# A change to a kernel

A Trainium2 kernel in Tile. Each change is traced through the code before it is run; then its result is given, and at the end why.

## The inputs

From the reference program:

~~~python
D_MODEL = 1024
BATCH = 1
SEQ = 1024
DEPTH = 1
GRID_W = 64
CTX_LEN = 256
D_MIX = D_MODEL
D_SGU = D_MIX // 2
SGU_HEADS = 4
SGU_HEAD_DIM = D_SGU // SGU_HEADS
CHUNK = 128
D_LRU = D_MIX - D_SGU
LRU_HEADS = 8
LRU_HEAD_DIM = D_LRU // LRU_HEADS
CONV_W = 4
CONV_PAD = (1, 2)
RG_C = 8.0
N_EXPERTS = 16
EC_FACTOR = 2
D_EXPERT = 2048
N_MOD = 6
D_IN = 2 * D_SGU + 2 * D_LRU
EPS = 1e-6
kernel_name = "hybrid_sgu_rglru_ecmoe_dit"
_drawn_inputs = setup_inputs
def setup_inputs(seed: int = 0) -> dict:
    key = jax.random.key(seed)
    ks = jax.random.split(key, 32)
    f32 = jnp.float32
    def nrm(k, shape, scale):
        return jax.random.normal(k, shape, f32) * scale
    a0 = jax.random.uniform(ks[20], (DEPTH, 2, D_LRU), f32, 0.9, 0.999)
    p = a0 ** (1.0 / RG_C)
    rg_lam = jnp.log(p) - jnp.log1p(-p)
    return {
        "x": nrm(ks[0], (BATCH, SEQ, D_MODEL), 1.0),
        "c": nrm(ks[1], (BATCH, D_MODEL), 1.0),
        "ctx": nrm(ks[2], (BATCH, CTX_LEN, D_MODEL), 1.0),
        "c_ctx": nrm(ks[3], (D_MODEL,), 1.0),
        "w_mod": nrm(ks[4], (DEPTH, D_MODEL, N_MOD * D_MODEL), 0.5 * D_MODEL ** -0.5),
        "b_mod": nrm(ks[5], (DEPTH, N_MOD * D_MODEL), 0.02),
        "norm1_g": 1.0 + nrm(ks[6], (DEPTH, D_MODEL), 0.02),
        "norm2_g": 1.0 + nrm(ks[7], (DEPTH, D_MODEL), 0.02),
        "w_in": nrm(ks[8], (DEPTH, D_MODEL, D_IN), D_MODEL ** -0.5),
        "sgu_g": 1.0 + nrm(ks[9], (DEPTH, D_SGU), 0.02),
        "sgu_w": nrm(ks[10], (DEPTH, SGU_HEADS, CHUNK, CHUNK), CHUNK ** -0.5),
        "sgu_b": 1.0 + nrm(ks[11], (DEPTH, SGU_HEADS, CHUNK), 0.02),
        "conv_w": nrm(ks[12], (DEPTH, CONV_W, D_LRU), CONV_W ** -0.5),
        "conv_b": nrm(ks[13], (DEPTH, D_LRU), 0.02),
        "rg_wa": nrm(ks[14], (DEPTH, 2, LRU_HEADS, LRU_HEAD_DIM, LRU_HEAD_DIM), LRU_HEAD_DIM ** -0.5),
        "rg_ba": nrm(ks[15], (DEPTH, 2, D_LRU), 0.02),
        "rg_wi": nrm(ks[16], (DEPTH, 2, LRU_HEADS, LRU_HEAD_DIM, LRU_HEAD_DIM), LRU_HEAD_DIM ** -0.5),
        "rg_bi": nrm(ks[17], (DEPTH, 2, D_LRU), 0.02),
        "rg_lam": rg_lam,
        "w_out": nrm(ks[18], (DEPTH, D_MIX, D_MODEL), D_MIX ** -0.5),
        "w_router": nrm(ks[19], (DEPTH, D_MODEL, N_EXPERTS), D_MODEL ** -0.5),
        "w1": nrm(ks[21], (DEPTH, N_EXPERTS, D_MODEL, D_EXPERT), D_MODEL ** -0.5),
        "w3": nrm(ks[22], (DEPTH, N_EXPERTS, D_MODEL, D_EXPERT), D_MODEL ** -0.5),
        "w2": nrm(ks[23], (DEPTH, N_EXPERTS, D_EXPERT, D_MODEL), D_EXPERT ** -0.5),
        "final_g": 1.0 + nrm(ks[24], (D_MODEL,), 0.02),
    }
def setup_inputs(seed=0):
    import zlib
    import numpy as np
    out = dict(_drawn_inputs(seed))
    spreads = {}
    factors = {'norm1_g': 4.958,
     'norm2_g': 8.0,
     'sgu_g': 8.0,
     'sgu_b': 8.0,
     'rg_ba': 8.0,
     'rg_bi': 8.0,
     'final_g': 2.839}
    for name, (base, spread) in spreads.items():
        noise = np.random.default_rng([zlib.crc32(name.encode()), seed]).standard_normal(out[name].shape)
        drawn = base * np.exp(spread * noise) if base else spread * noise
        out[name] = __import__('jax').numpy.asarray(drawn.astype(out[name].dtype))
    for name, factor in factors.items():
        out[name] = (out[name] * factor).astype(out[name].dtype)
    return out
~~~

## The kernel

This version passes the check below. Parts that the changes do not touch are left out, as marked.

~~~python
from contextlib import ExitStack
import concourse.bass as bass
import concourse.tile as tile
from concourse import mybir
from concourse._compat import with_exitstack
F32 = mybir.dt.float32
F32R = mybir.dt.float32r
BF = mybir.dt.bfloat16
I32 = mybir.dt.int32
AF = mybir.ActivationFunctionType
OP = mybir.AluOpType
AX = mybir.AxisListType
S = 1024
D = 1024
CTX = 256
NE = 16
FE = 2048
P = 128
CAP = 128
EPS = 1e-6
RAW = 12
LA = 2
class Two:
    def __init__(self, tiles, n):
        self.tiles, self.n = tiles, n
    def __getitem__(self, ix):
        i = ix[1]
        if isinstance(i, slice):
            h = i.start // self.n
            assert (i.stop - 1) // self.n == h
            i = slice(i.start - h * self.n, i.stop - h * self.n)
        else:
            h, i = divmod(i, self.n)
        return self.tiles[h][(ix[0], i) + tuple(ix[2:])]
@with_exitstack
def hybrid_layer(ctx, tc, x, c, ctxt, c_ctx, w_mod, b_mod, norm1_g, norm2_g, w_in, sgu_g, sgu_w,
# ... lines 37 to 39 left out
    V, A, PE, G = nc.vector, nc.scalar, nc.tensor, nc.gpsimd
    x = x[0]
    ctxt = ctxt[0]
    out = out[0]
    w_mod, w_in, w_out, w_router = w_mod[0], w_in[0], w_out[0], w_router[0]
    w1, w3, w2 = w1[0], w3[0], w2[0]
    con = ctx.enter_context(tc.tile_pool(name="con", bufs=1))
    rawp = ctx.enter_context(tc.tile_pool(name="raw", bufs=RAW))
    psp = ctx.enter_context(tc.tile_pool(name="ps", bufs=8, space=bass.MemoryType.PSUM))
    drp = ctx.enter_context(tc.tile_pool(name="dr", bufs=1, space=bass.MemoryType.DRAM))
    ctx.enter_context(tc.manual_schedule())
    x2d = drp.tile([S, D], F32, name="x2d")
    hx2d = drp.tile([S, D], F32, name="hx2d")
    def bank(shape, name):
        return psp.tile(shape, F32, name=name, tag="bk")
    def raw(shape, dt, name):
        return rawp.tile(shape, dt, name=name, tag="raw")
    def raw2(shape, dt, name):
        n = shape[1] // 2
        return Two([raw([shape[0], n] + shape[2:], dt, name) for _ in range(2)], n)
    units, ready, pieces = [], {}, []
    nsplit, nused = [0], [0]
    def load_next(n=1, queue=nc.sync):
        for _ in range(n):
            which, w, e, u = pieces.pop(0)
            q, h = divmod(u, 2)
            r = 4096 // w.shape[2]
            t = raw([P, 2048], F32, "raw")
            src = w[e, q * P * r:(q + 1) * P * r, :].rearrange("(p k) f -> p (k f)", p=P)
            queue.dma_start(t, src[:, h * 2048:(h + 1) * 2048])
            units.append(((which, e, u), t))
    def plan(which, w, e):
        pieces.extend((which, w, e, u) for u in range(8))
    def load(which, w, e):
        plan(which, w, e)
        while pieces:
            load_next()
    def presplit(n, eng, pool=None):
        while nsplit[0] < min(len(units), n):
            s = units[nsplit[0]][1]
            hi = (pool or sp).tile([P, 2048], F32R, name="hi")
            lo = (pool or sp).tile([P, 2048], F32R, name="lo")
            A.activation(hi, s, AF.Copy)
            eng.tensor_tensor(lo, s, hi, op=OP.subtract)
            ready[nsplit[0]] = (hi, lo)
            nsplit[0] += 1
    def unit(key):
        n = nused[0]
        nused[0] += 1
        assert units[n][0] == key
        presplit(max(n + 1 + LA, min(n + 3 + LA, 8)), V)
        return ready.pop(n)
    plan("1", w1, 0)
    plan("3", w3, 0)
    ph1 = ExitStack()
    wbs, bps, p0s = ExitStack(), ExitStack(), ExitStack()
    wb = wbs.enter_context(tc.tile_pool(name="wb", bufs=2, side="right"))
    bp = bps.enter_context(tc.tile_pool(name="bp", bufs=1, side="right"))
    p0 = p0s.enter_context(tc.tile_pool(name="p0", bufs=1, side="right"))
    prm = p0.tile([72, P], F32, name="prm")
    prm2 = p0.tile([56, P], F32, name="prm2")
# ... lines 101 to 106 left out
    def wblk(n):
        if n // 2 not in wraw:
            t = wb.tile([P, 8, 2 * P], F32, name="wraw")
            col = wcols[n // 2]
            nc.sync.dma_start(t, w_in[:, col:col + 2 * P].rearrange("(k p) f -> p k f", p=P))
            wraw[n // 2] = t
        return wraw[n // 2][:, :, (n % 2) * P:(n % 2 + 1) * P]
    wm0 = {}
    ctx_sb = p0.tile([P, 2, D], F32, name="ctx_sb")
# ... lines 116 to 126 left out
    jp = con.tile([P, P], I32, name="jp")
    G.iota(jp, pattern=[[1, P]], base=0, channel_multiplier=-1)
    ident = con.tile([P, P], F32, name="ident")
    V.tensor_scalar(ident, jp, 0.0, None, op0=OP.is_equal)
    iota_s = con.tile([P, P], F32, name="iota_s")
    G.iota(iota_s, pattern=[[1, P]], base=0, channel_multiplier=0,
           allow_small_or_imprecise_dtypes=True)
    tv = con.tile([P, 8, NE, 2], F32, name="tv")
# ... lines 135 to 144 left out
    ones = con.tile([P, 2], F32, name="ones")
    V.memset(ones, 1.0)
    pos = con.tile([P, 8, NE], F32, name="pos")
    epst = con.tile([P, 1], F32, name="epst")
    V.memset(epst, EPS)
    stat = con.tile([P, 3, 10], F32, name="stat")
    prmT = con.tile([P, P], F32, name="prmT")
    cc = p0.tile([P, 16], F32, name="cc")
    pp = bank([P, P], "pp")
    PE.transpose(pp[:, :16], prm[:16], ident[:16, :16])
    V.tensor_copy(cc, pp[:, :16])
    def rstd(dst, ssq, m, n, gap=lambda: None):
        V.tensor_scalar(m, ssq, 1.0 / n, EPS, op0=OP.mult, op1=OP.add)
        A.activation(dst, m, AF.Ln)
        A.activation(dst, dst, AF.Exp, scale=-0.5)
        gap()
        V.tensor_mul(m, m, dst)
        gap()
        V.tensor_mul(m, m, dst)
        gap()
        V.tensor_scalar(m, m, -0.5, 1.5, op0=OP.mult, op1=OP.add)
        gap()
        V.tensor_mul(dst, dst, m)
    cs = con.tile([P, 8, 2], F32, name="cs")
    sc = p0.tile([P, 16], F32, name="sc")
    A.activation(sc, cc, AF.Exp, scale=-1.0)
    V.tensor_scalar(sc, sc, 1.0, None, op0=OP.add)
# ... lines 172 to 174 left out
    cs4 = p0.tile([P, 8, 4], F32R, name="cs4")
    V.tensor_copy(cs4[:, :, 0:2], cs)
    V.tensor_sub(cs4[:, :, 2:4], cs, cs4[:, :, 0:2])
    mrow = p0.tile([4, 2048], F32, name="mrow")
    junk = p0.tile([P, D], F32, name="junk")
    def row_sq(v, o):
        A.activation(junk, v, AF.Square, accum_out=stat[:, 0, o:o + 1])
    def row_ln(o, n):
        G.tensor_scalar(stat[:, 1, o:o + n], stat[:, 0, o:o + n], 1.0 / D, EPS, op0=OP.mult, op1=OP.add)
        A.activation(stat[:, 2, o:o + n], stat[:, 1, o:o + n], AF.Ln)
        A.activation(stat[:, 2, o:o + n], stat[:, 2, o:o + n], AF.Exp, scale=-0.5)
    def row_nr(o, n):
        m, r = stat[:, 1, o:o + n], stat[:, 2, o:o + n]
        G.tensor_tensor(m, m, r, op=OP.mult)
        G.tensor_tensor(m, m, r, op=OP.mult)
        G.tensor_scalar(m, m, -0.5, 1.5, op0=OP.mult, op1=OP.add)
        G.tensor_tensor(r, r, m, op=OP.mult)
    def row_nrm(v, o):
        V.tensor_scalar(v, v, stat[:, 2, o:o + 1], None, op0=OP.mult)
    lam = prmT[:, 72:80]
    lt = p0.tile([P, 4, 8], F32, name="lt")
    c8 = con.tile([P, 2, 8], F32, name="c8")
# ... lines 197 to 214 left out
    def wsplit(n, eng=V):
        t = wblk(n)
        hi = wb.tile([P, 8, P], F32R, name="wh")
        lo = wb.tile([P, 8, P], F32R, name="wl")
        A.activation(hi, t, AF.Copy)
        eng.tensor_tensor(lo, t, hi, op=OP.subtract)
        return hi, lo
    pm = [bank([4, 512], "pm") for _ in range(4)]
    ctr = []
    def ctx_t(kp):
        p = bank([P, 2, CTX], "tp")
        for j in range(2):
            k = 2 * kp + j
            for t in range(2):
                PE.transpose(p[:, j, t * P:(t + 1) * P], ctx_sb[:, t, k * P:(k + 1) * P], ident)
        ctr.append(p)
    for k in range(8):
        hi = p0.tile([P, 2048], F32R, name="mhi", bufs=2)
        lo = p0.tile([P, 2048], F32R, name="mlo", bufs=2)
        for c0, n_ in (((0, 4),) if k < 7 else ((0, 1), (1, 1), (2, 1), (3, 1))):
            sl = slice(c0 * 512, (c0 + n_) * 512)
            A.activation(hi[:, sl], wm0[k][:, sl], AF.Copy)
# ... lines 237 to 255 left out
    for n in range(4):
        (A.copy if n % 2 else V.tensor_copy)(mrow[:, n * 512:(n + 1) * 512], pm[n])
    w_ = [wsplit(0), wsplit(1, G)]
    pt = bank([P, 16, 4], "pmt")
    for j in range(16):
        PE.transpose(pt[:, j], mrow[:, j * P:(j + 1) * P], ident[:4, :4])
    ctx_t(3)
    modc = con.tile([P, 16, 2], F32, name="modc")
    V.tensor_tensor(modc, pt[:, :, 0:2], prmT[:, 16:32].unsqueeze(2).to_broadcast([P, 16, 2]), op=OP.add)
    V.tensor_tensor(modc, pt[:, :, 2:4], modc, op=OP.add)
    A1 = con.tile([P, 8, 2], F32, name="A1")
    V.scalar_tensor_tensor(A1, modc[:, 8:16, :], 1.0,
# ... lines 268 to 274 left out
    NR = 6
    ring0 = p0.tile([P, NR, 512], F32, name="mt")
    later, nring = [], [0]
    def drain(n):
        while len(later) > n:
            later.pop(0)()
    def modsplit(srcs, k, s, hi, lo):
        w = 512 // len(srcs)
        n = nring[0]
        t = ring0[:, n % NR]
        for j, src in enumerate(srcs):
            d, sc_, sh_ = t[:, j * w:(j + 1) * w], A1[:, k + j, s:s + 1], sh1[:, k + j, s:s + 1]
            if n in (8, 9, 10, 11, 15, 19):
                A.activation(d, src, AF.Identity, bias=sh_, scale=sc_)
            else:
                V.tensor_scalar(d, src, sc_, sh_, op0=OP.mult, op1=OP.add)
        A.activation(hi, t, AF.Copy)
        if n % 4 == 1 and n > 3:
            G.tensor_tensor(lo, t, hi, op=OP.subtract)
        else:
            later.append(lambda: V.tensor_sub(lo, t, hi))
        nring[0] += 1
        drain(1)
    def cm_mm(p, w, act):
        for k in range(8):
            PE.matmul(p, w[0][:, k], act[0][:, k], start=(k == 0), stop=False)
            PE.matmul(p, w[1][:, k], act[0][:, k], start=False, stop=False)
            PE.matmul(p, w[0][:, k], act[1][:, k], start=False, stop=(k == 7))
    XX, XBT, GS, UU = {}, {}, {}, {}
    mcol = con.tile([P, 4, 8], F32, name="mcol")
    todo = [(g, k) for g in (0, 2, 1, 3) for k in range(8)]
    nload, ndone = [0], [0]
    def mod_load():
        n = nload[0]
        if n < len(todo):
            g, k = todo[n]
            nc.sync.dma_start(ring[:, n % 3], w_mod[k * P:(k + 1) * P, (2 + g) * D:(3 + g) * D])
            nload[0] += 1
    def mod_rows(cnt=1):
        for _ in range(cnt):
            n = ndone[0]
            k = todo[n][1]
            macc, row = ring[:, 3], ring[:, n % 3]
            if k == 0:
                V.tensor_scalar(macc, row, cs[:, k, 0:1], None, op0=OP.mult)
            else:
                V.scalar_tensor_tensor(macc, row, cs[:, k, 0:1], macc, op0=OP.mult, op1=OP.add)
            ndone[0] += 1
            mod_load()
    def mod_cols():
        g = todo[ndone[0] - 1][0]
        p = bank([P, 8, 2], "pm")
        for j in range(8):
            PE.matmul(p[:, j], ring[:, 3, j * P:(j + 1) * P], ones, start=True, stop=True)
        V.tensor_tensor(mcol[:, g], p[:, :, 0], prmT[:, 32 + 8 * g:40 + 8 * g], op=OP.add)
    def xx_mm(b, part, w):
        p = bank([P, 512], "px")
        if part == 0:
            p = p[:, :CTX]
        cm_mm(p, w, (hcT, hxT.get(0), hxT.get(1))[part])
        XX[b, part] = p
    xp = [bank([P, 2, CTX], "px")]
    XX[0, 0], XX[1, 0] = xp[0][:, 0], xp[0][:, 1]
    for hf in range(2):
        hxT[hf] = (raw2([P, 8, 512], F32R, "hxh"), raw2([P, 8, 512], F32R, "hxl"))
    tsrc = {}
    def t_step(u):
        if u < 4:
            tsrc[u] = ctr[u]
            return
        hf, k = divmod(u - 4, 8)
        tsrc[u] = bank([P, 512], "tp")
        for t in range(4):
            PE.transpose(tsrc[u][:, t * P:(t + 1) * P], xh[hf][:, t, k * P:(k + 1) * P], ident)
    def m_step(u):
        p = tsrc.pop(u)
        if u < 4:
            modsplit([p[:, 0], p[:, 1]], 2 * u, 1, hcT[0][:, 2 * u:2 * u + 2].rearrange("p a b -> p (a b)"),
                     hcT[1][:, 2 * u:2 * u + 2].rearrange("p a b -> p (a b)"))
        else:
            hf, k = divmod(u - 4, 8)
            modsplit([p], k, 0, hxT[hf][0][:, k], hxT[hf][1][:, k])
# ... lines 357 to 369 left out
    def sq(t):
        row_sq(xh[t // 4][:, t % 4], t)
    def nrm(*ts):
        for t in ts:
            row_nrm(xh[t // 4][:, t % 4], t)
    def ln(o, n):
        row_ln(o, n)
        row_nr(o, n)
    def lam_all():
        pp = bank([P, 56], "pp")
        PE.transpose(pp, prm2, ident[:56, :56])
        V.tensor_copy(prmT[:, 72:], pp)
        lam_consts()
# ... lines 383 to 385 left out
    after = {1: lambda: (sq(2), sq(3), nrm(0, 1)), 2: lambda: ln(2, 2), 3: lambda: nrm(2, 3),
             4: lambda: sq(4), 5: lambda: sq(5), 6: lambda: sq(6), 7: lambda: (sq(7), ln(4, 4)),
             8: lambda: nrm(4), 9: lambda: (nrm(5), lam_all()), 10: lambda: nrm(6), 11: lambda: nrm(7)}
    done = [0, 0]
    def x_steps(*upto):
        for n in range(2):
            while done[n] <= upto[n]:
                x_step(done[n], n)
                done[n] += 1
# ... lines 395 to 404 left out
    pu = ph1.enter_context(tc.tile_pool(name="pu", bufs=1))
    uT = pu.tile([P, 4, S], F32, name="uT")
    hs = raw2([P, 4, S], F32, "hs")
    gts = ExitStack()
    gp = gts.enter_context(tc.tile_pool(name="gp", bufs=1, side="right"))
    gwh = gp.tile([P, 4, P], F32R, name="gwh")
    gwl = gp.tile([P, 4, P], F32R, name="gwl")
    G.memset(gwh.bitcast(F32), 0.0)
    G.memset(gwl.bitcast(F32), 0.0)
    XB = CTX + S
    gwr = {}
    def load_gw(b):
        t = gp.tile([P, 2, 2, 64], F32, name="gwr", bufs=2)
        for ty, src in enumerate((rg_wa, rg_wi)):
            for hh in range(2):
                nc.sync.dma_start(t[hh * 64:(hh + 1) * 64, ty], src[0, :, 2 * b + hh].rearrange("d i j -> i d j"))
        gwr[b] = t
    def conv(b, part):
        p = XX.pop((b, part))
        if part == 0:
            XBT[b] = gp.tile([P, XB], F32, name="xb", bufs=2)
# ... lines 426 to 430 left out
        def cw(j):
            return prmT[:, 104 + 4 * j + b:105 + 4 * j + b]
        A.activation(dst, p, AF.Identity, bias=prmT[:, 120 + b:121 + b], scale=cw(1))
# ... lines 434 to 439 left out
    XS = {}
    def xb_split(b):
        xb = XBT[b]
        xbh = bp.tile([P, XB], F32R, name="xbh", tag="bh")
        xbl = bp.tile([P, XB], F32R, name="xbl", tag="bl")
        A.activation(xbh, xb, AF.Copy)
        V.tensor_sub(xbl, xb, xbh)
        XS[b] = (xbh, xbl)
    def gw_split(b):
        gr_ = gwr.pop(b)
        for hh in range(2):
            pr_ = slice(hh * 64, (hh + 1) * 64)
            s_ = gr_[pr_].rearrange("p a c j -> p (a c) j")
            A.activation(gwh[pr_, :, pr_], s_, AF.Copy)
            V.tensor_sub(gwl[pr_, :, pr_], s_, gwh[pr_, :, pr_])
    def gates_a(b):
        xb = XBT.pop(b)
        xbh, xbl = XS.pop(b)
        r = gp.tile([P, 2, XB], F32, name="gr")
        i = gp.tile([P, 2, XB], F32, name="gi")
        t = gp.tile([P, 2, XB], F32, name="gt")
        def mm(p, m, s0, n):
            PE.matmul(p, gwh[:, m], xbh[:, s0:s0 + n], start=True, stop=False)
            PE.matmul(p, gwl[:, m], xbh[:, s0:s0 + n], start=False, stop=False)
            PE.matmul(p, gwh[:, m], xbl[:, s0:s0 + n], start=False, stop=True)
# ... lines 465 to 478 left out
        for dr in range(2):
            j = 4 * dr + b
            q = bp.tile([P, XB], F32, name="gq", tag="bh")
# ... lines 482 to 485 left out
    def gates_sqrt(b):
        t = GS[b][2]
        if b < 3:
            gw_split(b + 1)
        A.activation(t[:, 0], t[:, 0], AF.Sqrt)
        if b < 3:
            xb_split(b + 1)
        A.activation(t[:, 1], t[:, 1], AF.Sqrt)
    def gates_b(b):
        r, i, t = GS.pop(b)
        for dr in range(2):
            V.tensor_mul(i[:, dr], i[:, dr], t[:, dr])
            o, a, d = i[:, dr], r[:, dr], i[:, dr]
            if dr:
                o, a, d = o[:, ::-1], a[:, ::-1], d[:, ::-1]
            V.tensor_tensor_scan(o, a, d, 0.0, op0=OP.mult, op1=OP.add)
        V.tensor_add(hs[:, b], i[:, 0, CTX:], i[:, 1, :S])
    def cm_block(n, w):
        UU[n] = [bank([P, 512], "pu") for _ in range(2)]
        for hf in range(2):
            cm_mm(UU[n][hf], w, hxT[hf])
    def u_evac(b):
        p = UU.pop(4 + b)
        for hf in range(2):
            A.activation(uT[:, b, hf * 512:(hf + 1) * 512], p[hf], AF.Copy)
    def load_wv(h):
        t = wb.tile([P, 8, 2 * P], F32, name="wvr", tag="wraw")
        nc.sync.dma_start(t, w_in[:, 512 + h * 256:768 + h * 256].rearrange("(k p) f -> p k f", p=P))
        return t
# ... lines 515 to 564 left out
    pr = ph1.enter_context(tc.tile_pool(name="pr", bufs=1))
    recT = [pr.tile([P, 4, S], F32R, name=n) for n in ("rech", "recl")]
    wvs = ExitStack()
    wvp = wvs.enter_context(tc.tile_pool(name="wvp", bufs=1, side="right"))
    wv = {}
    def split_wv(h, t):
        if h == 0:
            hi = wvp.tile([P, 8, 2 * P], F32R, name="wvh")
            lo = wvp.tile([P, 8, 2 * P], F32R, name="wvl")
# ... lines 574 to 577 left out
        else:
            wv[h] = []
            for k in range(0, 8, 4):
                hi = wb.tile([P, 4, 2 * P], F32R, name="wvh1", tag="wh")
                lo = wb.tile([P, 4, 2 * P], F32R, name="wvl1", tag="wl")
# ... lines 583 to 585 left out
    GG = {}
    def g_gelu(b, hf):
        t = pr.tile([P, 512], F32, name="gg", bufs=2)
        A.activation(t, UU[8 + b][hf], AF.Gelu_apprx_tanh)
        (V if hf else G).tensor_tensor(t, t, hs[:, b, hf * 512:(hf + 1) * 512], op=OP.mult)
        GG[b, hf] = t
    def g_split(b, hf):
        t = GG.pop((b, hf))
        sl = slice(hf * 512, (hf + 1) * 512)
        A.activation(recT[0][:, b, sl], t, AF.Copy)
        V.tensor_sub(recT[1][:, b, sl], t, recT[0][:, b, sl])
    def g_evac(*bs, rows=0):
        hv = [(b, hf) for b in bs for hf in (1, 0)]
        for n, (b, hf) in enumerate(hv):
            if n > 1:
                g_split(*hv[n - 2])
            g_gelu(b, hf)
            mod_rows(rows)
        g_split(*hv[-2])
        g_split(*hv[-1])
    def row_bcast(dst, col):
        for h in range(2):
            p = bank([P, 512], "rb")
            for j in range(4):
                PE.transpose(p[:, j * P:(j + 1) * P],
                             col[:, 4 * h + j:4 * h + j + 1].to_broadcast([P, P]), ident)
            A.activation(dst[h] if isinstance(dst, list) else dst[:, h * 512:(h + 1) * 512], p, AF.Copy)
# ... lines 613 to 615 left out
    g1row = [wvp.tile([P, 512], F32, name=f"g1row{n}") for n in range(2)]
# ... lines 617 to 620 left out
    pv = ph1.enter_context(tc.tile_pool(name="pv", bufs=1))
    vst = pv.tile([P, 3, 32], F32, name="vst")
    PV = {}
    def v_mm(t, h):
        if h == 0:
            PV[t] = bank([P, 512], "pv")
        hi, lo = hxT[t // 4]
        ts = slice((t % 4) * P, (t % 4 + 1) * P)
        o = PV[t][:, h * 256:(h + 1) * 256]
        for k in range(8):
            wh, wl = wv[h][k]
            PE.matmul(o, hi[:, k, ts], wh, start=(k == 0), stop=False)
            PE.matmul(o, hi[:, k, ts], wl, start=False, stop=False)
            PE.matmul(o, lo[:, k, ts], wh, start=False, stop=(k == 7))
    def v_evac(t):
        p = PV.pop(t)
        A.activation(gv[:, t], p, AF.Gelu_apprx_tanh)
        junk = psp.tile([P, 512], F32, name="junk2", tag="bk")
        for h in range(4):
            A.activation(junk[:, h * P:(h + 1) * P], gv[:, t, h * P:(h + 1) * P], AF.Square,
                         accum_out=vst[:, 0, 4 * t + h:4 * t + h + 1])
    def v_norm(h):
        rstd(vst[:, 2, 16 * h:16 * h + 16], vst[:, 0, 16 * h:16 * h + 16], vst[:, 1, 16 * h:16 * h + 16], P)
        for t in range(4 * h, 4 * h + 4):
            g3 = gv[:, t].rearrange("p (h c) -> p h c", h=4)
            V.tensor_tensor(g3, g3, vst[:, 2, 4 * t:4 * t + 4].unsqueeze(2).to_broadcast([P, 4, P]),
                            op=OP.mult)
    SPA = {}
    def spatial_mm(t):
        SPA[t] = p = bank([P, 4, P], "ss")
        for h in range(4):
            PE.matmul(p[:, h], gv[:, t, h * P:(h + 1) * P], wsT[:, h], start=True, stop=True)
    def spatial_ew(t, eng=None):
        p = SPA.pop(t)
        for h in range(4):
            V.scalar_tensor_tensor(gv[:, t, h * P:(h + 1) * P], p[:, h], prmT[:, 124 + h:125 + h],
                                   brow[:, h], op0=OP.mult, op1=OP.add)
        (eng or G).tensor_tensor(uT[:, :, t * P:(t + 1) * P], uT[:, :, t * P:(t + 1) * P],
                        gv[:, t].rearrange("p (h c) -> p h c", h=4), op=OP.mult)
    YH = {}
    def y_split(t):
        yh = pe_.tile([P, 4, P], F32R, name="yh", bufs=2)
        yl = pe_.tile([P, 4, P], F32R, name="yl", bufs=2)
        A.activation(yh, uT[:, :, t * P:(t + 1) * P], AF.Copy)
        (G if t else V).tensor_tensor(yl, uT[:, :, t * P:(t + 1) * P], yh, op=OP.subtract)
        YH[t] = (yh, yl)
    wo = {}
    def load_wo(h):
        return [(k, load_wo2(h, k)) for k in (0, 2)]
    def load_wo2(h, k):
        t = wb.tile([P, 2, D], F32, name="wor", tag="wraw")
        nc.sync.dma_start(t, w_out[h * 512 + k * P:h * 512 + (k + 2) * P].rearrange("(k p) f -> p k f", p=P))
        return t
    def scale_wo(h, ts):
        for k, t in ts:
            for n in range(2):
                v = t[:, :, n * 512:(n + 1) * 512]
                G.tensor_tensor(v, v, g1row[n][:, None, :].to_broadcast([P, 2, 512]), op=OP.mult)
    def split_wo(h, ts):
        wo[h] = (raw2([P, 4, D], F32R, "woh"), raw2([P, 4, D], F32R, "wol"))
        hi, lo = wo[h]
        for k0, t in ts:
            for k in range(2):
                A.activation(hi[:, k0 + k], t[:, k], AF.Copy)
                V.tensor_sub(lo[:, k0 + k], t[:, k], hi[:, k0 + k])
    wsr = wb.tile([P, 4, P], F32, name="wsr", tag="wraw")
# ... lines 687 to 696 left out
    wsT, brow = [pr.tile([P, 512], F32, name="gg", bufs=2).rearrange("p (h q) -> p h q", h=4) for _ in range(2)]
    nc.sync.dma_start(brow.rearrange("p a b -> p (a b)"),
                      bass.AP(tensor=sgu_b.tensor, offset=sgu_b.offset, ap=[[0, P], [1, 512]]))
    p = bank([P, 4, P], "ws")
    for h in range(4):
# ... lines 702 to 730 left out
    split_wo(0, wor0)
    wvs.close()
    wbs.close()
    pes = ExitStack()
    pe_ = pes.enter_context(tc.tile_pool(name="pe", bufs=1, side="right"))
    y_split(0)
# ... lines 737 to 740 left out
    A2 = pe_.tile([P, D], F32, name="A2row")
    SH2 = pe_.tile([P, D], F32, name="SH2row")
    a2c = pe_.tile([P, 8], F32, name="a2c")
    wr = pe_.tile([P, 8, NE], F32, name="wr")
# ... lines 745 to 747 left out
    def x_load(t):
        XR[t] = pe_.tile([P, D], F32, name="xr", bufs=2)
        nc.sync.dma_start(XR[t], x[t * P:(t + 1) * P])
    x_load(0)
    x_load(1)
    load_next(2)
    affs = tv[:, :, :, 1]
    ss = pe_.tile([P, 8, 8], F32, name="ss8")
    groups = ((0,), (1, 2), (3, 4), (5,), (6,), (7,))
    WS, SS = [[pe_.tile([P, 64], F32, name=f"{c_}{i}") for i in range(2)] for c_ in "WS"]
    for w in WS:
        G.memset(w, 0.0)
    WS, SS = [[v_[i % 2][:64 * len(g_)] for i, g_ in enumerate(groups)] for v_ in (WS, SS)]
    tri = pe_.tile([P, P], BF, name="tri")
    V.tensor_scalar(tri, jp, 0.0, None, op0=OP.is_gt)
    oneb = pe_.tile([P, P], BF, name="oneb")
    G.memset(oneb, 1.0)
    pre = [pe_.tile([P, 2, 12, NE], BF, name=f"pre{i}") for i in range(4)]
    for v in pre:
        G.memset(v, 0.0)
    def out_mm(t, h, ks=range(4), ns=(0, 1)):
        ts = slice(t * P, (t + 1) * P)
        if t not in PW:
            PW[t] = [bank([P, 512], "pw") for _ in range(2)]
        yh, yl = (recT[0][:, :, ts], recT[1][:, :, ts]) if h else YH[t]
        pw = PW[t]
        wh, wl = wo[h]
        for k in ks:
# ... lines 776 to 780 left out
            for n in ns:
                PE.matmul(pw[n], yl[:, k], wh[:, k, n * 512:(n + 1) * 512], start=False, stop=en)
    fills = []
    fills2, done2 = [], [0]
    def fill(n=1):
        for _ in range(n):
            if fills and not callable(fills[0]) and done2[0] >= fills[0]:
                fills.pop(0)
            if fills and callable(fills[0]):
                fills.pop(0)()
            if fills2:
                fills2.pop(0)()
                done2[0] += 1
    def wait2():
        fills.append(done2[0] + len(fills2))
    def res_add(t, n):
        xr = XR[t][:, n * 512:(n + 1) * 512]
        V.tensor_add(xr, PW[t][n], xr)
    def qkp(v, q0, nq):
        return v[:, q0 * 256:(q0 + nq) * 256].rearrange("t (q k p) -> t q p k", q=nq, k=2)
    def qpk(v, q0, nq):
        return v[:, q0 * 256:(q0 + nq) * 256].rearrange("t (q p k) -> t q p k", q=nq, k=2)
    def scaled(dst, v, q0, nq):
        G.tensor_tensor(qkp(dst, q0, nq), qpk(v, q0, nq), qpk(A2, q0, nq), op=OP.mult)
    def norm2_a(t):
        xr = XR[t]
        for n in range(2):
            res_add(t, n)
        TM[t] = pe_.tile([P, D], F32, name="tm")
        scaled(TM[t], xr, 0, 4)
        nc.sync.dma_start(x2d[t * P:(t + 1) * P], xr)
        H2[t] = pe_.tile([P, D], F32, name="hx2", bufs=2)
        A.activation(H2[t], xr, AF.Square, accum_out=ss[:, t, 0:1])
    def norm2_b(t):
        hx2 = H2[t]
        tm = TM.pop(t)
        rstd(ss[:, t, 1:2], ss[:, t, 0:1], ss[:, t, 2:3], D, fill)
        fill()
        V.scalar_tensor_tensor(hx2, tm, ss[:, t, 1:2], SH2, op0=OP.mult, op1=OP.add)
        nc.sync.dma_start(hx2d[t * P:(t + 1) * P], hx2)
    HT, PL = {}, {}
    def router_t(t, hs=(0, 1)):
        hx2 = H2[t]
        if t not in HT:
            HT[t] = pe_.tile([P, 8, P], F32, name="hxT2")
        for h in hs:
            p = bank([P, 4, P], "ht")
            for k in range(4):
                PE.transpose(p[:, k], hx2[:, (4 * h + k) * P:(4 * h + k + 1) * P], ident)
            A.activation(HT[t][:, 4 * h:4 * h + 4], p, AF.Copy)
    def router_mm(t):
        hT = HT.pop(t)
        PL[t] = pl = bank([P, NE], "pl")
        for k in range(8):
            PE.matmul(pl, hT[:, k], wr[:, k], start=(k == 0), stop=(k == 7))
    def router_sm(t):
        pl = PL.pop(t)
        V.tensor_reduce(ss[:, t, 4:5], pl, axis=AX.X, op=OP.max, negate=True)
        ex = pe_.tile([P, NE], F32, name="ex", bufs=2)
        A.activation(ex, pl, AF.Exp, bias=ss[:, t, 4:5], accum_out=ss[:, t, 5:6])
        fill()
        V.reciprocal(ss[:, t, 6:7], ss[:, t, 5:6])
        fill()
        V.tensor_scalar(affs[:, t], ex, ss[:, t, 6:7], None, op0=OP.mult)
    def router_w(t):
        pt = bank([NE, P], "pt")
        PE.transpose(pt, affs[:, t], ident)
        i = [t in g_ for g_ in groups].index(True)
        w, st = WS[i], 32 * len(groups[i])
        o = 32 * (t - groups[i][0])
        for h in range(2):
            A.activation(w[o + st * h:o + st * h + NE], pt[:, h * 64:(h + 1) * 64], AF.Copy)
    def bt(n, f):
        nm = "bt" if f is fills else "bt2"
        return pe_.tile([n, CAP], F32, name=nm, bufs=3)
    def q_bitonic(n, v, dst, f=fills):
        h = CAP // 2
        while h:
            o = dst if h == 1 else bt(n, f)
            def step(o=o, v=v, h=h):
                a = v.rearrange("p (n two h) -> p n two h", two=2, h=h)
                b = o.rearrange("p (n two h) -> p n two h", two=2, h=h)
                V.tensor_tensor(b[:, :, 0], a[:, :, 0], a[:, :, 1], op=OP.max)
                V.tensor_tensor(b[:, :, 1], a[:, :, 0], a[:, :, 1], op=OP.min)
            f.append(step)
            v = o
            h //= 2
    def q_sort(i, dst, f=fills):
        s, w = SS[i], WS[i]
        n = s.shape[0] // 2
        for r in range(0, 64, 8):
            f.append(lambda r=r: V.max(s[:, r:r + 8], w))
            if r + 8 < 64:
                f.append(lambda r=r: V.match_replace(w, s[:, r:r + 8], w, -1.0))
        c_ = pe_.tile([n, CAP], F32, name="bc" if f is fills else "bc2")
        def join():
            V.tensor_copy(c_[:, 64:][:, ::-1], s[n:])
            V.tensor_copy(c_[:, :64], s[:n])
        f.append(join)
        q_bitonic(n, c_, dst, f)
    def q_fold(s, dst):
        z = pe_.tile([32, CAP], F32, name="bz")
        m = bt(32, fills)
        fills.append(lambda: V.tensor_copy(z[:, ::-1], s[32:64]))
        fills.append(lambda: V.tensor_tensor(m, s[:32], z, op=OP.max))
        q_bitonic(32, m, dst)
    def q_merge(a, b, dst, f=fills):
        m = bt(32, f)
        f.append(lambda: V.tensor_tensor(m, a, b[:, ::-1], op=OP.max))
        q_bitonic(32, m, dst, f)
    LP = pe_.tile([64, CAP], F32, name="LP")
    LS = [pe_.tile([32, CAP], F32, name=f"LS{i}") for i in range(2)]
    L1, L3, L4, L5 = [pe_.tile([32, CAP], F32, name=f"L{i}") for i in (1, 3, 4, 5)]
# ... lines 894 to 900 left out
    tm = pe_.tile([P, D], F32, name="tm")
    row_bcast(tm, mcol[:, 1])
    V.tensor_copy(qkp(SH2, 0, 4), qpk(tm, 0, 4))
    fgc = con.tile([P, 8], F32, name="fgc")
    fgr = pe_.tile([8, P], F32, name="fgr", tag="bc")
# ... lines 906 to 941 left out
    xr, hx2, tm = XR[7], pe_.tile([P, D], F32, name="hx2", bufs=2), pe_.tile([P, D], F32, name="tm")
# ... lines 943 to 971 left out
    fill(1)
    ph1.close()
    tvr = ctx.enter_context(tc.tile_pool(name="tvp", bufs=1)).tile([P, 8, NE, 4], F32R, name="tvr")
    sp = ctx.enter_context(tc.tile_pool(name="sp", bufs=LA + 1))
# ... lines 976 to 987 left out
    for h in range(2):
        sl = slice(h * 512, (h + 1) * 512)
        V.scalar_tensor_tensor(hx2[:, sl], tm[:, sl], rs, SH2[:, sl], op0=OP.mult, op1=OP.add)
        router_t(7, (h,))
    nc.sync.dma_start(hx2d[7 * P:], hx2)
    load_next(2)
    presplit(1, G)
    router_mm(7)
    fill(12)
    router_sm(7)
    router_w(7)
    A.activation(tvr[:, :, :, 1], affs, AF.Copy)
    for i in (0, 3):
        A.activation(tvr[:, :, :, i], tv[:, :, :, 0], AF.Copy)
    assert not fills
    q_sort(5, L5)
    while fills or fills2:
        fill()
    presplit(2, G)
    m = bt(32, fills)
    V.tensor_tensor(m, LS[0], L5[:, ::-1], op=OP.max)
    T = pe_.tile([32, 1], F32, name="T")
    V.tensor_reduce(T, m, axis=AX.X, op=OP.min)
    V.tensor_sub(tvr[:, :, :, 2], affs, tvr[:, :, :, 1])
    pb = bank([P, 32], "pb")
    PE.transpose(pb, T.to_broadcast([32, P]), ident[:32, :32])
    tbb = pb[:, None, :NE].to_broadcast([P, 8, NE])
    ge = pe_.tile([P, 2, 8, NE], F32, name="ge")
    V.tensor_tensor(pre[0][:, 0, 4:], affs, tbb, op=OP.is_gt)
    V.tensor_tensor(pre[0][:, 1, 4:], affs, tbb, op=OP.is_equal)
    for i in range(3):
        V.tensor_add(pre[i + 1][:, :, 4:], pre[i][:, :, 4:], pre[i][:, :, 4 - 2 ** i:12 - 2 ** i])
# ... lines 1020 to 1025 left out
    PE.matmul(pq, oneb, pre[3][:, 0, 11:12].to_broadcast([P, 8, NE]), start=False, stop=True)
    gt, eq = ge[:, 0], ge[:, 1]
    FAR = 4096.0
    V.scalar_tensor_tensor(gt, pg, -FAR, pre[0][:, 0, 4:], op0=OP.add, op1=OP.mult)
    V.scalar_tensor_tensor(eq, pq, -FAR, pre[0][:, 1, 4:], op0=OP.add, op1=OP.mult)
    V.scalar_tensor_tensor(pos, gt, FAR, eq, op0=OP.add, op1=OP.add)
    presplit(3, G)
    pes.close()
    mp = ctx.enter_context(tc.tile_pool(name="mp", bufs=1))
    sxs = ExitStack()
    sx = sxs.enter_context(tc.tile_pool(name="sx", bufs=2))
    xe, ix, xT, sg, hT = {}, {}, {}, {}, {}
    OH = {}
    def route_oh(e):
        oh = mp.tile([P, 8, P], F32R, name="oh", tag="xe", bufs=2)
        V.tensor_tensor(oh, iota_s[:, None, :].to_broadcast([P, 8, P]),
                        pos[:, :, e:e + 1].to_broadcast([P, 8, P]), op=OP.is_equal)
        OH[e] = oh
    def route(e):
        oh = OH.pop(e)
        p = bank([P, 4], "pr")
        for t in range(8):
            PE.matmul(p, oh[:, t], tvr[:, t, e, :], start=(t == 0), stop=(t == 7))
        i = mp.tile([P, 1], I32, name="ix", bufs=4)
        g = mp.tile([P, 1], F32, name="gate", bufs=4)
        V.tensor_copy(i, p[:, 0:1])
        V.tensor_reduce(g, p[:, 1:3], axis=AX.X, op=OP.add)
        if e == NE - 1:
            V.tensor_copy(ixf, p[:, 0:1])
        ix[e] = (i, g)
        xe[e] = mp.tile([P, D], F32, name="xe", bufs=2)
        G.indirect_dma_start(out=xe[e], out_offset=None, in_=hx2d,
                             in_offset=bass.IndirectOffsetOnAxis(ap=i[:, :1], axis=0))
    def transpose_x(e):
        pool = mb if e % 2 else mp
        hi = pool.tile([P, 8, P], F32R, name="xth")
        lo = pool.tile([P, 8, P], F32R, name="xtl")
        for h in range(2):
            p = bank([P, 4, P], "xp")
            for k in range(4):
                PE.transpose(p[:, k], xe[e][:, (4 * h + k) * P:(4 * h + k + 1) * P], ident)
            A.activation(hi[:, 4 * h:4 * h + 4], p, AF.Copy)
            V.tensor_sub(lo[:, 4 * h:4 * h + 4], p, hi[:, 4 * h:4 * h + 4])
        xT[e] = (hi, lo)
    def up(which, e, mid):
        pt = [bank([P, 512], "h" + which) for _ in range(4)]
        hi, lo = xT[e]
        for k in range(8):
            wh, wl = unit((which, e, k))
            for bs in (((0, 1), (2, 3)) if k == 0 else ((0, 1, 2, 3),)):
                for b in bs:
                    PE.matmul(pt[b], hi[:, k], wh[:, b * 512:(b + 1) * 512], start=(k == 0), stop=False)
                for b in bs:
                    PE.matmul(pt[b], hi[:, k], wl[:, b * 512:(b + 1) * 512], start=False, stop=False)
                for b in bs:
                    PE.matmul(pt[b], lo[:, k], wh[:, b * 512:(b + 1) * 512], start=False, stop=(k == 7))
            if k in mid:
                mid[k]()
        return pt
    def silu(e, pt):
        sg[e] = []
        for b in range(4):
            s = mb.tile([P, 4, P], F32, name="sg", bufs=4)
            A.activation(s.rearrange("t j p -> t p j"), pt[b].rearrange("t (p j) -> t p j", j=4), AF.Silu)
            sg[e].append(s)
    def hidden(e, pt):
        for b in range(4):
            s = sg[e][b]
            V.tensor_mul(s, s, pt[b].rearrange("t (p j) -> t j p", j=4))
    def transpose_h(e, bs):
        for b in bs:
            p = bank([P, 4, P], "hp")
            for j in range(4):
                PE.transpose(p[:, j], sg[e][b][:, j], ident)
            hi = mb.tile([P, 4, P], F32R, name="hth", bufs=4)
            lo = mb.tile([P, 4, P], F32R, name="htl", bufs=4)
            A.activation(hi, p, AF.Copy)
            V.tensor_sub(lo, p, hi)
            hT[e, b] = (hi, lo)
    def down(e, mid={}):
        pt = [bank([P, 512], "ye") for _ in range(2)]
        for u in range(8):
            wh, wl = unit(("2", e, u))
            hi, lo = hT[e, u // 2]
            for j2 in range(2):
                j = (u % 2) * 2 + j2
                st_, en = (u == 0 and j2 == 0), (u == 7 and j2 == 1)
                for n in range(2):
                    PE.matmul(pt[n], hi[:, j], wh[:, j2 * 1024 + n * 512:j2 * 1024 + n * 512 + 512],
                              start=st_, stop=False)
                for n in range(2):
                    PE.matmul(pt[n], hi[:, j], wl[:, j2 * 1024 + n * 512:j2 * 1024 + n * 512 + 512],
                              start=False, stop=False)
                for n in range(2):
                    PE.matmul(pt[n], lo[:, j], wh[:, j2 * 1024 + n * 512:j2 * 1024 + n * 512 + 512],
                              start=False, stop=en)
            if u in mid:
                mid[u]()
        ye = mb.tile([P, D], F32, name="ye")
        i, g = ix[e]
        for n in range(2):
            V.scalar_tensor_tensor(ye[:, n * 512:(n + 1) * 512], pt[n], g, g2row[:, n * 512:(n + 1) * 512],
                                   op0=OP.mult, op1=OP.mult)
        if e + 1 < NE:
            G.indirect_dma_start(out=x2d, out_offset=bass.IndirectOffsetOnAxis(ap=i[:, :1], axis=0),
                                 in_=ye, in_offset=None, compute_op=OP.add)
        return ye
    load_next(2)
    route_oh(0)
    route(0)
    load_next(1, G)
    while pieces:
        load_next()
    presplit(4, V, sx)
    route_oh(1)
    presplit(5, V, sx)
    g2row = mp.tile([P, D], F32, name="g2row")
    row_bcast(g2row, mcol[:, 3])
    transpose_x(0)
    p1 = up("1", 0, {1: lambda: route(1)})
    sxs.close()
    mb = ctx.enter_context(tc.tile_pool(name="mb", bufs=1))
    silu(0, p1)
    ixf = mp.tile([P, 1], F32, name="ixf")
    for e in range(NE):
# ... lines 1151 to 1162 left out
        if nxt:
            mid[2] = lambda: transpose_x(e + 1)
        if e + 2 < NE:
            mid[3] = lambda: route_oh(e + 2)
            mid[6] = lambda: route(e + 2)
        if nxt:
            hidden(e, up("3", e, mid))
            p1 = up("1", e + 1, {2: lambda: transpose_h(e, (0, 1)), 4: lambda: transpose_h(e, (2, 3))})
            silu(e + 1, p1)
            if e + 2 < NE:
                down(e)
        else:
            A.preload_act_table_set("sqrt_and_others")
            iw = mp.tile([P, S], F32, name="iw", tag="xe", bufs=2)
            G.iota(iw, pattern=[[1, S]], base=0, channel_multiplier=0, allow_small_or_imprecise_dtypes=True)
            ohT = mp.tile([P, S], F32R, name="ohT", tag="xth")
            V.tensor_scalar(ohT, iw, ixf, None, op0=OP.is_equal)
            fg = mp.tile([P, D], F32, name="fg", tag="xe", bufs=2)
            row_bcast(fg, fgc)
            hidden(e, up("3", e, mid))
            down(e - 1, {u: lambda b=b: transpose_h(e, (b,)) for b, u in enumerate((1, 3, 5, 7))})
    xf = [raw2([P, 4, D], F32, "xf") for _ in range(2)]
    fs = mp.tile([P, 3, 8], F32, name="fs")
    for q in range(4):
        nc.sync.dma_start(xf[q // 2][:, q % 2 * 2:q % 2 * 2 + 2],
                          x2d[q * 256:(q + 1) * 256].rearrange("(t p) d -> p t d", p=P))
    ye = down(NE - 1)
    yh = mb.tile([P, D], F32R, name="yh", tag="xth")
    yl = mb.tile([P, D], F32R, name="yl", tag="xtl")
# ... lines 1192 to 1195 left out
    FP, XS = {}, {}
    def spread(t, add):
        v = xf[t // 4][:, t % 4]
        FP[t] = [bank([P, 512], "fp") for _ in range(2)]
        for n in range(2):
            sl = slice(n * 512, (n + 1) * 512)
            p = FP[t][n]
            if add:
                PE.matmul(p, ident, v[:, sl], start=True, stop=False)
            PE.matmul(p, ohT[:, t * P:(t + 1) * P], yh[:, sl], start=not add, stop=False)
            PE.matmul(p, ohT[:, t * P:(t + 1) * P], yl[:, sl], start=False, stop=True)
        if add:
            XS[t] = FP[t]
    def residual(t):
        v = xf[t // 4][:, t % 4]
        for n in range(2):
            V.tensor_add(v[:, n * 512:(n + 1) * 512], v[:, n * 512:(n + 1) * 512], FP[t][n])
        XS[t] = [v]
    fo = {}
    def square(t):
        if t not in fo:
            fo[t] = raw([P, 2, D], F32, "fo")
        w = D // len(XS[t])
        for n, v in enumerate(XS[t]):
            A.activation(fo[t][:, 1, n * w:(n + 1) * w], v, AF.Square, accum_out=fs[:, n, t:t + 1])
        m = epst
        if len(XS[t]) > 1:
            m = fs[:, 0, t:t + 1]
            A.activation(m, m, AF.Identity, bias=epst, scale=1.0 / D)
        A.activation(fs[:, 2, t:t + 1], fs[:, len(XS[t]) - 1, t:t + 1], AF.Sqrt, bias=m, scale=1.0 / D)
    GM = set()
    def gains(t):
        fo[t] = raw([P, 2, D], F32, "fo")
        G.tensor_tensor(fo[t][:, 0], XS[t][0], fg, op=OP.mult)
        GM.add(t)
    def finish(t):
        o, r = fo[t][:, 0], fs[:, 2, t:t + 1]
        V.reciprocal(r, r)
        w = D // len(XS[t])
        for n, v in enumerate(XS[t]):
            sl = slice(n * w, (n + 1) * w)
            if t in GM:
                V.tensor_scalar(o, o, r, None, op0=OP.mult)
            else:
                V.scalar_tensor_tensor(o[:, sl], v, r, fg[:, sl], op0=OP.mult, op1=OP.mult)
        nc.sync.dma_start(out[t * P:(t + 1) * P], o)
# ... lines 1242 to 1271 left out
_INS = ['x', 'c', 'ctx', 'c_ctx', 'w_mod', 'b_mod', 'norm1_g', 'norm2_g', 'w_in', 'sgu_g', 'sgu_w',
        'sgu_b', 'conv_w', 'conv_b', 'rg_wa', 'rg_ba', 'rg_wi', 'rg_bi', 'rg_lam', 'w_out', 'w_router',
        'w1', 'w3', 'w2', 'final_g']
_OUTS = [((1, 1024, 1024), 'float32')]
def kernel(**inputs):
# ... lines 1277 to 1283 left out
    for name in _INS:
        a = _np.ascontiguousarray(inputs[name])
        arrays[f"in_{name}_dram"] = a
        args.append(nc.dram_tensor(f"in_{name}_dram", a.shape, _mybir.dt.from_np(a.dtype),
                                   kind="ExternalInput").ap())
    for i, (shape, dtype) in enumerate(_OUTS):
        dt = _mybir.dt.from_np(_np.dtype(dtype))
        args.append(nc.dram_tensor(f"out_{i}_dram", shape, dt, kind="ExternalOutput").ap())
# ... lines 1292 to 1294 left out
    got = tuple(r.results[0][f"out_{i}_dram"] for i in range(len(_OUTS)))
    return got[0]
~~~

## The check

Each version is built for the chip and then run in the instruction-level simulator with its race detector on. The run must end, and the outputs must be finite and agree with the reference within bounds. A version can fail by a data race, a semaphore race, a deadlock, NaN or inf, wrong values, a read of memory that it has not written, or a refusal by the build. The simulator fills memory that was never written with NaN and refuses most reads of bytes that still belong to an earlier tile. Tile gives a tile its slot at its first write; tiles of one tag take their slots in the order in which the code first writes them, while other ready work may be reordered; a deadlock over slots is found when the kernel is built.

## Change 1, to the kernel above

~~~diff
--- before.py
+++ after.py
@@ -45,13 +45,15 @@
     w1, w3, w2 = w1[0], w3[0], w2[0]
     con = ctx.enter_context(tc.tile_pool(name="con", bufs=1))
     rawp = ctx.enter_context(tc.tile_pool(name="raw", bufs=RAW))
-    psp = ctx.enter_context(tc.tile_pool(name="ps", bufs=8, space=bass.MemoryType.PSUM))
+    pss = ExitStack()
+    psp = pss.enter_context(tc.tile_pool(name="ps", bufs=8, space=bass.MemoryType.PSUM))
     drp = ctx.enter_context(tc.tile_pool(name="dr", bufs=1, space=bass.MemoryType.DRAM))
     ctx.enter_context(tc.manual_schedule())
     x2d = drp.tile([S, D], F32, name="x2d")
     hx2d = drp.tile([S, D], F32, name="hx2d")
-    def bank(shape, name):
-        return psp.tile(shape, F32, name=name, tag="bk")
+    banks = [psp, psp]
+    def bank(shape, name, small=0):
+        return banks[small].tile(shape, F32, name=name, tag="bk")
     def raw(shape, dt, name):
         return rawp.tile(shape, dt, name=name, tag="raw")
     def raw2(shape, dt, name):
@@ -991,7 +993,7 @@
         router_t(7, (h,))
     nc.sync.dma_start(hx2d[7 * P:], hx2)
     load_next(2)
-    presplit(1, G)
+    presplit(1, V)
     router_mm(7)
     fill(12)
     router_sm(7)
@@ -1001,14 +1003,13 @@
         A.activation(tvr[:, :, :, i], tv[:, :, :, 0], AF.Copy)
     assert not fills
     q_sort(5, L5)
+    fills.insert(8, lambda: V.tensor_sub(tvr[:, :, :, 2], affs, tvr[:, :, :, 1]))
     while fills or fills2:
         fill()
-    presplit(2, G)
     m = bt(32, fills)
     V.tensor_tensor(m, LS[0], L5[:, ::-1], op=OP.max)
     T = pe_.tile([32, 1], F32, name="T")
     V.tensor_reduce(T, m, axis=AX.X, op=OP.min)
-    V.tensor_sub(tvr[:, :, :, 2], affs, tvr[:, :, :, 1])
     pb = bank([P, 32], "pb")
     PE.transpose(pb, T.to_broadcast([32, P]), ident[:32, :32])
     tbb = pb[:, None, :NE].to_broadcast([P, 8, NE])
@@ -1029,7 +1030,6 @@
     V.scalar_tensor_tensor(gt, pg, -FAR, pre[0][:, 0, 4:], op0=OP.add, op1=OP.mult)
     V.scalar_tensor_tensor(eq, pq, -FAR, pre[0][:, 1, 4:], op0=OP.add, op1=OP.mult)
     V.scalar_tensor_tensor(pos, gt, FAR, eq, op0=OP.add, op1=OP.add)
-    presplit(3, G)
     pes.close()
     mp = ctx.enter_context(tc.tile_pool(name="mp", bufs=1))
     sxs = ExitStack()
@@ -1043,7 +1043,7 @@
         OH[e] = oh
     def route(e):
         oh = OH.pop(e)
-        p = bank([P, 4], "pr")
+        p = bank([P, 4], "pr", 1)
         for t in range(8):
             PE.matmul(p, oh[:, t], tvr[:, t, e, :], start=(t == 0), stop=(t == 7))
         i = mp.tile([P, 1], I32, name="ix", bufs=4)
@@ -1061,7 +1061,7 @@
         hi = pool.tile([P, 8, P], F32R, name="xth")
         lo = pool.tile([P, 8, P], F32R, name="xtl")
         for h in range(2):
-            p = bank([P, 4, P], "xp")
+            p = bank([P, 4, P], "xp", 1)
             for k in range(4):
                 PE.transpose(p[:, k], xe[e][:, (4 * h + k) * P:(4 * h + k + 1) * P], ident)
             A.activation(hi[:, 4 * h:4 * h + 4], p, AF.Copy)
@@ -1082,19 +1082,20 @@
             if k in mid:
                 mid[k]()
         return pt
+    def silu1(e, pt, b):
+        s = mb.tile([P, 4, P], F32, name="sg", bufs=4)
+        A.activation(s.rearrange("t j p -> t p j"), pt[b].rearrange("t (p j) -> t p j", j=4), AF.Silu)
+        sg.setdefault(e, []).append(s)
     def silu(e, pt):
-        sg[e] = []
         for b in range(4):
-            s = mb.tile([P, 4, P], F32, name="sg", bufs=4)
-            A.activation(s.rearrange("t j p -> t p j"), pt[b].rearrange("t (p j) -> t p j", j=4), AF.Silu)
-            sg[e].append(s)
+            silu1(e, pt, b)
     def hidden(e, pt):
         for b in range(4):
             s = sg[e][b]
             V.tensor_mul(s, s, pt[b].rearrange("t (p j) -> t j p", j=4))
     def transpose_h(e, bs):
         for b in bs:
-            p = bank([P, 4, P], "hp")
+            p = bank([P, 4, P], "hp", 1)
             for j in range(4):
                 PE.transpose(p[:, j], sg[e][b][:, j], ident)
             hi = mb.tile([P, 4, P], F32R, name="hth", bufs=4)
@@ -1139,6 +1140,10 @@
     presplit(4, V, sx)
     route_oh(1)
     presplit(5, V, sx)
+    pss.close()
+    for i, n in enumerate((6, 2)):
+        banks[i] = ctx.enter_context(tc.tile_pool(name=f"ps{n}", bufs=n, space=bass.MemoryType.PSUM,
+                                                  reuse_waits="tile"))
     g2row = mp.tile([P, D], F32, name="g2row")
     row_bcast(g2row, mcol[:, 3])
     transpose_x(0)
@@ -1168,9 +1173,10 @@
         if nxt:
             hidden(e, up("3", e, mid))
             p1 = up("1", e + 1, {2: lambda: transpose_h(e, (0, 1)), 4: lambda: transpose_h(e, (2, 3))})
-            silu(e + 1, p1)
             if e + 2 < NE:
-                down(e)
+                down(e, {u: lambda b=b: silu1(e + 1, p1, b) for b, u in enumerate((0, 2, 4, 6))})
+            else:
+                silu(e + 1, p1)
         else:
             A.preload_act_table_set("sqrt_and_others")
             iw = mp.tile([P, S], F32, name="iw", tag="xe", bufs=2)
~~~

### Trace

1. The diff, in order.
 - PSUM pool `psp` (8 banks, tag `bk`) moves from `ctx` to `pss`. `bank` gains `small` and picks from `banks`.
 - `presplit(1, G)` becomes `presplit(1, V)`: pool `sp`, tags `hi`/`lo`, unit 0.
 - The subtract into `tvr[:, :, :, 2]` becomes entry 8 of `fills`. `presplit(2, G)` is removed.
 - `presplit(3, G)` is removed.
 - `route`, `transpose_x` and `transpose_h` ask for small banks.
 - `silu` is cut into `silu1`, tag `sg`, four slots.
 - After `presplit(5, V, sx)`, `pss` closes and PSUM pools of 6 and 2 banks open with `reuse_waits="tile"`.
 - `down(e)` gets `silu1(e + 1, p1, b)` at u = 0, 2, 4, 6.

2. The pool hunk. `v_evac` uses `psp.tile` directly, before `pss.close()`. Up to the close, `banks = [psp, psp]`, so both values of `small` reach the same 8 banks. Then 6 + 2 = 8 banks of 2 KiB, which is what the Trainium skill gives per partition. Calls of `bank` look up `banks[small]` when they run, so the replaced entries are seen. What `reuse_waits="tile"` does exactly is not printed. No order fault follows from the printed lines here.

3. `presplit(1, V)`. `A.activation(hi, s, AF.Copy)` writes `hi` in SBUF, then `V.tensor_tensor(lo, s, hi, ...)` reads two SBUF operands, both starting at partition 0. That is legal on the Vector engine, and `sp` is open by then. It closes.

4. The moved subtract. It reads `affs` and `tvr[..., 1]`; `A.activation(tvr[:, :, :, 1], affs, AF.Copy)` stands before the insertion. Are there at least 8 entries? `assert not fills` makes the list empty, and `q_sort(5, L5)` adds 8 max steps, 7 replacements, a join and 7 bitonic steps, 23 in all. Entry 8 lands among the max/replace steps and is callable. The `while fills or fills2` loop runs it before `route` reads `tvr`. Safe.

5. The removed splits. Does any later line take over units 1 and 2, and in which pool? `presplit` loops `while nsplit[0] < min(len(units), n)`.
 - Before: unit 0, unit 1, unit 2 by the three `G` calls, all in `sp`, whose `bufs=LA + 1` is 3. Then `presplit(4, V, sx)` split unit 3 and `presplit(5, V, sx)` unit 4, in `sx` with `bufs=2`. That is 3 + 2 slots for five units.
 - After: unit 0 in `sp`, `nsplit` = 1. `while pieces: load_next()` has loaded all 16 units, so `presplit(4, V, sx)` now splits units 1, 2 and 3 in `sx`, and `presplit(5, V, sx)` unit 4 in `sx`.
 - `sx` is still `tc.tile_pool(name="sx", bufs=2)`. Tag `hi` therefore gets four tiles over two slots, and so does tag `lo`. Two of the three `sp` slots stay empty.
 - Lines 1020 to 1025, 976 to 987 and others are left out; the printed calls alone account for the former split sequence.

6. Slots of `hi` in `sx`, by first write: unit 1 takes slot 0, unit 2 takes slot 1, unit 3 needs slot 0 again. When is unit 1's tile released? Its readers are `V.tensor_tensor(lo, s, hi, ...)` and the matmuls of `up("1", 0, ...)` at k = 1, where `unit(("1", 0, 1))` does `ready.pop(1)`. So `A.activation(hi, ...)` of unit 3 must wait for those matmuls.

7. Can the matmuls at k = 1 run while ACT waits there? They use `hi[:, 1]` and `lo[:, 1]` of `xT[0]`. These are written in `transpose_x(0)` by `A.activation(hi[:, 4 * h:4 * h + 4], p, AF.Copy)` and `V.tensor_sub(lo...)`. In the code, both come after `presplit(4, V, sx)` and `presplit(5, V, sx)`, after `row_bcast(g2row, mcol[:, 3])` too. The kernel is under `tc.manual_schedule()`, so ACT takes its instructions as written, and the Trainium skill states that the ScalarE queue is strict FIFO. The cycle is: ACT at unit 3's `hi` waits for the PE matmul at k = 1; that matmul waits for `xT[0]`; `xT[0]` waits for an ACT copy behind unit 3's `hi`. The k = 0 matmuls also need `xT[0]`, so PE cannot even start `up`.

8. Does something break the cycle? Reordering of ready work would have to move the ACT copies of `transpose_x(0)` ahead of unit 3's split, against a manual schedule. The lookahead in `unit` does not help: for n = 0 it calls `presplit(max(3, min(5, 8)))` = 5, and `nsplit` is already 5, so nothing is sent to `sp`. `sxs.close()` comes only after `up`. Compare the raw loads: 16 units pass through `RAW = 12` slots, but there the waiting queues are sync and, for one load, GpSimd, and the split of units 0 to 3 runs on ACT and V without depending on those later loads; that wait forms no cycle. The former five-slot count explains why the original line-up works: at n = 2 units 2, 5, 6 hold `sp` and 3, 4 hold `sx`. Here the count is short by two.

9. The remaining places. In `down(e)`, big banks hold p1's 4 plus `ye`'s 2, which is 6, equal to the pool. `silu1(e + 1, p1, b)` takes the `sg` slot of `sg[e][b]`, whose last reader `PE.transpose` in `transpose_h(e, ...)` was issued inside the preceding `up`. The `setdefault` appends in order b = 0 to 3. At e = NE - 2, `silu(e + 1, p1)` is called outright. `hidden(e + 1)` comes after all four. In the last trip `row_bcast(fg, fgc)` uses big banks in turn with the four of `up`. These places hold.

10. Weighing. The only fault is the two-slot `sx` pool asked to hold units 1 to 4 before any matmul reads them. It does not depend on timing: ACT's wait for a slot precedes the ACT work on which the release rests. A build that checks slots should find the cycle; no access reaches stale bytes, because the slot is never granted. The forecast is a deadlock, with the doubt resting on reordering and on the left-out lines.

Verdict before the run: it deadlocks (chance of passing: 6 in 100).

### Result

The version deadlocked.

~~~text
DeadlockException: Deadlock detected!
Tile hi_3917 (needed by I-3919, InstActivation from kernel.py::84) is waiting for a slot of tag 'hi' (without tag= or offset=, a tile's tag is its name) of pool 'sx' (bufs=2); all of that tag's slots are held by hi_3909, hi_3913.
Tile raw_3907 (needed by I-3908, InstDMACopy from kernel.py::71) is waiting for a slot of tag 'raw' (without tag= or offset=, a tile's tag is its name) of pool 'raw' (bufs=12); all of that tag's slots are held by raw_3309, raw_3564, raw_3566, raw_3568, raw_3570, raw_3677, raw_3679, raw_3722, raw_3724, raw_3882, raw_3884, raw_3905.
If the tiles on a line above must be live at the same time, raise bufs= for their tag or give some of them another tag.
  line 1298, in kernel: with _tile.TileContext(nc) as tc:
~~~

## Trying a fix

Steps 5 to 7 found it: `hi_3917` is unit 3's, while `hi_3909` and `hi_3913`, units 1 and 2, hold both `sx` slots. `raw_3907` likely follows, waiting for unit 3's raw slot. Units 1 and 2 must go to the two empty `sp` slots first.

~~~diff
--- before.py
+++ after.py
@@ -1138,4 +1138,5 @@
     while pieces:
         load_next()
+    presplit(3, V)
     presplit(4, V, sx)
     route_oh(1)
~~~

Units 0 to 2 fill the three `sp` slots and units 3 and 4 the two of `sx`, so no split before `up` waits for an `up` matmul. From k = 1 on, `unit` puts units 5, 6 and 7 over 0, 1 and 2, whose matmuls stand earlier. Splitting unit 3 also frees its raw slot. The pools keep their sizes. The remaining doubt is whether the left-out closing lines, which order `spread`, fit six PSUM banks. Chance of passing: 87 in 100.

The patched version passed the check.

The pass confirms that filling `sp` before `sx` breaks the slot cycle, and that the left-out closing lines fit six big banks in the check. The patched version was not run on a chip. The patch cures the fault, adds no surplus order and gives up nothing of the change. That the units "must go" to `sp` is too strong: by the order on ACT, the splits of units 3 and 4 could also stand after `transpose_x(0)`, untested. The other hunks were not tested alone.

## Why change 1 failed

A split that stands on ACT before the copies of `transpose_x(0)` needs a slot that no `up` matmul has to give back. The rule comes from the code's order on ACT and from the slots that the pools open with. Before the change, the three `G` calls left exactly two units for `sx`, so every early split found a free slot.

On a chip. The build stops while the instructions are being ordered, so no program exists and nothing reaches a chip.

The trace in hindsight. Step 5 decided it by running the counter through the remaining calls, and steps 6 and 7 closed the cycle; all three hold. Step 8's doubt about reordering is settled: the build reported the deadlock, so no reordering broke the cycle. Its judgement of the raw loads holds too, since their wait ended with the cycle. Step 2 left the effect of `reuse_waits="tile"` open. The patched version keeps the pools of 6 and 2 banks, the `silu1` split and the moved subtract, so the places of steps 2, 4 and 9 passed the check there.

To carry over. When a change deletes calls that advance a shared counter such as `nsplit`, rerun the counter through the remaining calls and count how many tiles each pool must now hold before the first reader that can free one. A later call with another `pool` argument silently takes over the skipped work.
